# A change to a kernel

A Trainium2 kernel in raw Bass. Each change is traced through the code before it is run; then its result is given, and at the end why.

## The inputs

From the reference program:

~~~python
D_MODEL = 1024
BATCH = 1
SEQ = 256
DEPTH = 2
HEAD_DIM = 64
N_HEADS = D_MODEL // HEAD_DIM
ATTN_WIDTH = N_HEADS * HEAD_DIM
ATTN_SCALE = HEAD_DIM ** -0.5
N_MIXERS = 4
Q_BLOCK = 128
ROW_CHUNK = 128
REL_BUCKETS = 32
REL_MAX_DIST = 2048
DILATED_PAIRS = ((128, 1), (512, 4), (2048, 16))
SB_CLIP = 60.0
NSA_KV_HEADS = 4
NSA_GROUP = N_HEADS // NSA_KV_HEADS
NSA_KV_WIDTH = NSA_KV_HEADS * HEAD_DIM
NSA_CMP_LEN = 32
NSA_CMP_STRIDE = 16
NSA_CMP_HIDDEN = 256
NSA_SEL_BLOCK = 64
NSA_TOP_N = 16
NSA_WINDOW = 512
MOBA_BLOCK = 256
MOBA_TOP_K = 3
N_EXPERTS = 16
N_GROUPS = 4
EXPERTS_PER_GROUP = N_EXPERTS // N_GROUPS
MOE_TOP_K = 2
D_EXPERT = 256
MOE_BLOCK = 256
DEEPNORM_ALPHA = (2 * DEPTH) ** 0.25
DEEPNORM_BETA = (8 * DEPTH) ** -0.25
LN_EPS = 1e-5
NEG_INF = -1e30
FORCED_SCORE = 1e9
GROUP_HEADS = 4
GROUP_WIDTH = D_MODEL // N_GROUPS
HEAD_DIM_2 = GROUP_WIDTH // GROUP_HEADS
MIX_WIDTH = N_GROUPS * GROUP_WIDTH
CONV_WIDTH = 3
RWKV_DECAY_RANK = 64
RET_CHUNK = 128
def setup_inputs(seed=0):
    out = dict(first_inputs(seed))
    for name, value in second_inputs(seed + 1).items():
        if name != "x":
            out[name + "_2"] = value
    return out
def setup_inputs(seed=0):
    import zlib
    import numpy as np
    out = dict(_drawn_inputs(seed))
    spreads = {}
    factors = {'ffn1_norm_2': 3.624,
     'rwkv_w2_f_2': 8.0,
     'rwkv_w2_b_2': 8.0,
     'rwkv_a0_f_2': 4.785,
     'rwkv_a0_b_2': 4.973,
     'rwkv_a2_f_2': 4.368,
     'rwkv_a2_b_2': 4.38,
     'rwkv_k_k_2': 21.942,
     'rwkv_k_a_2': 5.891,
     'rwkv_lnx_g_2': 8.0,
     'rwkv_lnx_b_2': 30.454,
     'ret_gn_g_2': 7.527,
     'mla_q_a_norm_2': 8.0,
     'mla_kv_a_norm_2': 8.0,
     'ffn2_norm_2': 5.382,
     'final_norm_2': 8.29}
    for name, (base, spread) in spreads.items():
        noise = np.random.default_rng([zlib.crc32(name.encode()), seed]).standard_normal(out[name].shape)
        drawn = base * np.exp(spread * noise) if base else spread * noise
        out[name] = jnp.asarray(drawn.astype(out[name].dtype))
    for name, factor in factors.items():
        out[name] = (out[name] * factor).astype(out[name].dtype)
    return out
~~~

## The kernel

This version passes the check below. Parts that the changes do not touch are left out, as marked.

~~~python
from contextlib import ExitStack
import concourse.bass as bass
import numpy as np
from concourse import mybir
F32 = mybir.dt.float32
F32R = mybir.dt.float32r
I32 = mybir.dt.int32
U32 = mybir.dt.uint32
ALU = mybir.AluOpType
ACT = mybir.ActivationFunctionType
AX_X = mybir.AxisListType.X
P = 128
SEQ = 256
TILES = SEQ // P
D = 1024
KC = D // P
HD = 64
HEADS = 16
PAIRS = HEADS // 2
GROUPS = 3
# ... lines 21 to 28 left out
UNIT = 3 * KC * P
SLOTS = 4
# ... lines 31 to 49 left out
def constants():
    r, c = np.arange(P)[:, None], np.arange(P)[None, :]
    out = {"ident": (r == c) * 1.0, "flip": (r + c == P - 1) * 1.0}
    def turn(half, lo, hi):
# ... lines 54 to 61 left out
    out["turn_ret"] = turn(32, 0, 128)
    out["turn_mla"] = turn(16, 64, 96)
# ... lines 64 to 91 left out
    out["hot"] = hot.reshape(P, -1)
    pick = np.zeros((P, EXPERTS, P))
    pick[np.arange(EXPERTS), np.arange(EXPERTS), :] = 1.0
    out["pick"] = pick.reshape(P, -1)
    lower4 = np.tril(np.ones((4, 4)), -1)
    out["before"] = np.tile(lower4.reshape(1, 16), (P, 1))
# ... lines 98 to 101 left out
def layout(inputs):
    f = {k: np.asarray(v) for k, v in inputs.items()}
    def rows(w):
        return w.reshape(-1, P, w.shape[-1]).transpose(1, 0, 2)
    def glu(gate, up, down):
        n = gate.shape[1] // P
        g = gate.reshape(KC, P, n, P).transpose(2, 1, 0, 3).reshape(n, P, -1)
        u = up.reshape(KC, P, n, P).transpose(2, 1, 0, 3).reshape(n, P, -1)
        return np.concatenate([g, u, down.reshape(n, P, D)], 2)
# ... lines 111 to 117 stand in the diff
    out["proj_w"] = np.stack([rows(w)[:, order].reshape(P, 4, 2 * D).transpose(1, 0, 2)
                              for w, order in ((f["dil_w_out"][0], range(KC)), (f["sb_w_out"][0], range(KC)),
                                               (f["w_out_2"][0], mixers), (f["w_out_2"][1], mixers))])
    moe = []
    for l in range(DEPTH):
        g = f["exp_w_gate"][l].transpose(1, 0, 2).reshape(D, -1)
        u = f["exp_w_up"][l].transpose(1, 0, 2).reshape(D, -1)
        moe.append(glu(g, u, f["exp_w_down"][l].reshape(-1, D)))
# ... lines 126 to 129 left out
    for l in range(DEPTH):
        w = f["w_in_2"][l]
        cut = np.cumsum([256] * 6 + [64, 64, 64, 64, 128] + [256] * 4 + [384, 160])[:-1]
        (cx, cb, cc, r, k, v, wdf, wdb, adf, adb, gd, rq, rk, rv, rg, qa, kva) = np.split(w, cut, axis=1)
        z64 = np.zeros((D, 64), np.float32)
        kr = np.concatenate([z64, kva[:, 128:], np.zeros((D, 32), np.float32)], 1)
        u = np.concatenate([cx, cb, cc, rq, rk, rv, rg, qa, kva[:, :128], kr, r, k, v, wdf, wdb, adf, adb, gd,
                            np.zeros((D, 256), np.float32)], 1)
        mix.append(u.reshape(KC, P, U_CHUNKS // 3, 3 * P).transpose(2, 1, 0, 3).reshape(U_CHUNKS // 3, P, UNIT))
        qb = f["mla_q_b_2"][l].reshape(384, 4, 96)
        qb = np.concatenate([qb, np.zeros((384, 4, 32), np.float32)], 2).reshape(384, 512)
        kvb = f["mla_kv_b_2"][l].reshape(P, 4, 128)
        small.append(np.concatenate([
            np.concatenate([f["rwkv_w2_f_2"][l], f["rwkv_w2_b_2"][l]], 0),
            np.concatenate([f["rwkv_a2_f_2"][l], f["rwkv_a2_b_2"][l]], 0),
            f["rwkv_g2_2"][l], rows(qb).reshape(P, -1),
            kvb[:, :, :64].reshape(P, 256), kvb[:, :, 64:].reshape(P, 256)], 1))
        col = lambda a: a.reshape(-1, P).T
        vec.append(np.concatenate([
# ... lines 149 to 151 left out
            col(f["rwkv_r_k_2"][l].reshape(-1)), col(f["rwkv_lnx_g_2"][l]), col(f["rwkv_lnx_b_2"][l]),
# ... lines 153 to 163 left out
class Ring:
    def __init__(self):
        self.count = [0] * SLOTS
        self.silent = [0] * SLOTS
        self.next = 0
        self.units = 0
    def take(self, n, parts=True):
        out = []
        self.units += n if parts else 0
# ... lines 173 to 177 left out
    def skip(self, slots, turns):
        for s in slots:
            self.count[s] += turns
def build_kernel(nc, d, out):
    ctx = ExitStack()
    consts = constants()
    with ctx:
# ... lines 185 to 189 left out
        def place(name, at, shape, dt=F32):
            return nc.alloc_sbuf_tensor_at(name, shape, dt, offset=base + 4 * at)
        n_tab = sum(consts[k].shape[1] for k in CONST_ORDER)
        plan, at = {}, 0
        for name, size in (("x", TILES * D), ("xT_hi", KC * SEQ), ("xT_lo", KC * SEQ), ("oT", KC * SEQ),
                           ("ring", SLOTS * UNIT), ("small", N_SMALL), ("rowv", 2 * D), ("zero", 256), ("stat", 32),
                           ("lead", 8), ("PC", 16), ("om", 8), ("scratch", 22016), ("vec", DEPTH * N_VEC + 4),
                           ("tab", n_tab)):
            plan[name] = at
            at += size
        x = place("x_rows", plan["x"], [P, TILES, D])
        xT_hi = place("xT_hi", plan["xT_hi"], [P, KC, SEQ], F32R)
        xT_lo = place("xT_lo", plan["xT_lo"], [P, KC, SEQ], F32R)
        oT = place("oT", plan["oT"], [P, KC, SEQ])
# ... lines 204 to 209 stand in the diff
        vec = place("vec", plan["vec"], [P, DEPTH, N_VEC])
        rowv = place("rowv", plan["rowv"], [P, 2, D])
        stat = place("stat", plan["stat"], [P, TILES, 16])
        lead = place("lead", plan["lead"], [P, TILES, 4])
        zero = place("zero", plan["zero"], [P, 512], mybir.dt.bfloat16)
        scratch = place("scratch", plan["scratch"], [P, 22016])
        psum = ctx.enter_context(nc.psum_tensor("psum", [P, 8, 512], F32))
        rel_dram = nc.dram_tensor("rel_dram", [HEADS, GROUPS * 3 * P], F32, kind="Internal").ap()
# ... lines 218 to 222 left out
        def carve(at, *shape):
            size = int(np.prod(shape))
            v = scratch[:, at:at + size]
# ... lines 226 to 232 left out
        glu_hi = place("glu_hi", plan["scratch"] + 2048, [P, SLOTS, SEQ], F32R)
        glu_lo = place("glu_lo", plan["scratch"] + 3072, [P, SLOTS, SEQ], F32R)
        hn = carve(4096, TILES, D)
        route_w = carve(4096, EXPERTS, SEQ)
        pick = early[:, 0:2048].rearrange("p (e n) -> p e n", e=EXPERTS)
        router_w = early[:, 2048:2176].rearrange("p (k e) -> p k e", k=KC)
# ... lines 239 to 243 left out
        xTr_hi = place("xTr_hi", plan["scratch"] + 5376, [P, KC, SEQ], F32R)
        xTr_lo = place("xTr_lo", plan["rowv"], [P, KC, SEQ], F32R)
        qk_sb = carve(0, 2, GROUPS, 2 * SEQ)
        v_sb = carve(3072, 2, GROUPS, TILES * P)
# ... lines 248 to 258 left out
        ring_full = [sem(f"ring_full{i}") for i in range(SLOTS)]
        ring_free = [sem(f"ring_free{i}") for i in range(SLOTS)]
        x_loaded, ident_loaded, tables_loaded = sem("x_loaded"), sem("ident_loaded"), sem("tables_loaded")
        early_loaded, router_loaded = sem("early_loaded"), sem("router_loaded")
# ... lines 263 to 270 left out
        high_ready, low_ready = sem("high_ready"), sem("low_ready")
# ... lines 272 to 277 left out
        qk_ready, qk_copied = sem("qk_ready"), sem("qk_copied")
        v_ready, v_copied = sem("v_ready"), sem("v_copied")
# ... lines 280 to 292 left out
        def load_units(sp, units, n, floats):
            r = sync_ring
# ... lines 295 to 297 left out
            def load(k, s, value, src):
                if not isinstance(value, int) or value > 0:
                    sp.wait_ge(ring_free[s], value)
                sp.dma_start(ring[:, s, 0:floats], src).then_inc(ring_full[s], 16)
            freed = lambda s: r.count[s] - r.silent[s]
            start = 1 if min(freed(s) for s in lanes) < 1 else 0
            for k in range(start * SLOTS):
                load(k, lanes[k], freed(lanes[k]), units[k])
                r.count[lanes[k]] += 1
            if turns - start > 1:
                with sp.Fori(0, turns - start) as i:
                    for k, s in enumerate(lanes):
                        src = units[bass.ds(i * SLOTS + (start * SLOTS + k), 1)].rearrange("o p n -> (o p) n")
                        load(k, s, i + freed(s), src)
                r.skip(lanes, turns - start)
                start = turns
            for k in range(start * SLOTS, n):
                s = lanes[k % SLOTS]
# ... lines 316 to 334 stand in the diff
            nc.tensor.matmul(dst, w_hi, m_lo, start=False, stop=False, **kw)
            return nc.tensor.matmul(dst, w_lo, m_hi, start=False, stop=stop, **kw)
        def act_split(j, i=0, floats=UNIT):
            s = (act_ring.next + j) % SLOTS
            nc.scalar.wait_ge(ring_full[s], i * 16 + 16 * (act_ring.count[s] + j // SLOTS + 1))
            nc.scalar.copy(ring_hi[:, s, 0:floats], ring[:, s, 0:floats]).then_inc(high_ready, 1)
        def dve_split(j, i=0, floats=UNIT):
            s = (dve_ring.next + j) % SLOTS
            nc.vector.wait_ge(high_ready, i * SLOTS + (dve_ring.units + j + 1))
            nc.vector.tensor_tensor(ring_lo[:, s, 0:floats], ring[:, s, 0:floats],
                                    ring_hi[:, s, 0:floats].bitcast(F32), ALU.subtract).then_inc(low_ready, 1)
# ... lines 346 to 358 left out
        def dve_norm(update, ln=False, rms=False, gain=None, turn=True, flip=False):
# ... lines 360 to 371 left out
            if ln:
# ... lines 373 to 382 left out
                for t in range(TILES):
                    v.scalar_tensor_tensor(out=x[:, t, :], in0=x[:, t, :], scalar=lead[:, t, 0:1],
                                           in1=rowv[:, 0, :], op0=ALU.subtract, op1=ALU.mult)
# ... lines 386 to 405 left out
            if not turn:
                v.drain()
                return
            for side in range(2 if flip else 1):
                x_hi, x_lo = ((xT_hi, xT_lo), (xTr_hi, xTr_lo))[side]
                for b in range(4):
                    u.turned += 1
                    v.wait_ge(turned_high, u.turned)
                    for c in range(2):
                        lo, hi = x_lo[:, 2 * b + c, :], x_hi[:, 2 * b + c, :].bitcast(F32)
                        src = psum[:, b, c * SEQ:(c + 1) * SEQ]
                        if gain is None:
                            last = v.tensor_tensor(lo, src, hi, ALU.subtract)
                        else:
                            last = v.scalar_tensor_tensor(out=lo, in0=src, scalar=gain[:, 2 * b + c:2 * b + c + 1],
                                                          in1=hi, op0=ALU.mult, op1=ALU.subtract)
                    last.then_inc(turned_used, 1)
        def act_norm(ln=False, rms=False, gain=None, turn=True, flip=False):
# ... lines 424 to 428 left out
            if rms:
                for t in range(TILES):
# ... lines 431 to 437 left out
                    nc.scalar.activation(lead[:, t, 2:3], lead[:, t, 0:1], ACT.Sqrt, bias=eps["rms"],
                                         scale=1.0 / D).then_inc(dev_ready, 1)
            if ln or rms:
                u.acc += 1
            for side in range((2 if flip else 1) if turn else 0):
                x_hi = (xT_hi, xTr_hi)[side]
                for b in range(4):
                    u.turned += 1
                    nc.scalar.wait_ge(turned, u.turned)
                    if gain is None:
                        last = nc.scalar.copy(x_hi[:, 2 * b:2 * b + 2, :].rearrange("p c n -> p (c n)"), psum[:, b, :])
# ... lines 449 to 456 left out
        def pe_turn(rows, flip=False, counted=True, warm=0):
            u = pe_u
            pe_warm(warm, 0)
            for side in range(2 if flip else 1):
                for t in range(TILES):
# ... lines 462 to 464 left out
                    for b in range(4):
                        if side and t == 0:
                            nc.tensor.wait_ge(turned_used, u.turned - 3 + b)
                        for c in range(2):
                            src = rows[:, t, (2 * b + c) * P:(2 * b + c + 1) * P]
                            dst = psum[:, b, c * SEQ + t * P:c * SEQ + (t + 1) * P]
                            if side:
                                dst = psum[:, b, c * SEQ + (1 - t) * P:c * SEQ + (2 - t) * P]
                                last = nc.tensor.matmul(dst, src, T["flip"], start=True, stop=True)
                            else:
                                last = nc.tensor.transpose(dst, src, T["ident"])
# ... lines 476 to 478 left out
        def pe_project(ready, value):
            nc.tensor.wait_ge(ready, value)
            for u, (s, _) in enumerate(pe_ring.take(4)):
                nc.tensor.wait_ge(low_ready, pe_ring.units - 3 + u)
# ... lines 483 to 485 left out
                for c in range(2):
                    k = 2 * u + c
                    for t in range(TILES):
                        tok = slice(t * P, (t + 1) * P)
                        for n in range(2):
                            cols = slice(c * D + n * 512, c * D + (n + 1) * 512)
                            last = products(psum[:, 4 + 2 * t + n, :], xT_hi[:, k, tok], xT_lo[:, k, tok],
                                            ring_hi[:, s, cols], ring_lo[:, s, cols],
                                            start=(k == 0), stop=(k == KC - 1))
# ... lines 495 to 497 left out
        def pe_project_some(slots, units, first=True, last_units=True, ready=None, value=0):
            for u in units:
                s, turn = slots[u]
                nc.tensor.wait_ge(ring_full[s], 16 * (turn + 1))
                if first and u == units[0]:
                    nc.tensor.wait_ge(acc_used, 2 * pe_u.acc)
                for c in range(2):
# ... lines 505 to 507 left out
                    for t in range(TILES):
                        for n in range(2):
                            last = nc.tensor.matmul(
                                psum[:, 4 + 2 * t + n, :], oT[:, k, t * P:(t + 1) * P],
                                ring[:, s, c * D + n * 512:c * D + (n + 1) * 512],
# ... lines 513 to 518 left out
        def act_output(u, ready, value):
            nc.scalar.wait_ge(ready, value)
            nc.scalar.copy(xT_hi[:, 2 * u:2 * u + 2, :], oT[:, 2 * u:2 * u + 2, :]).then_inc(o_high, 1)
            act_u.o += 1
        def dve_output(u):
            dve_u.o += 1
            nc.vector.wait_ge(o_high, dve_u.o)
            nc.vector.tensor_tensor(xT_lo[:, 2 * u:2 * u + 2, :], oT[:, 2 * u:2 * u + 2, :],
                                    xT_hi[:, 2 * u:2 * u + 2, :].bitcast(F32), ALU.subtract).then_inc(o_low, 1)
# ... lines 528 to 535 left out
        def pe_glu(chunks):
            base, s0, units = glu_done["pe"], pe_ring.next, pe_ring.units
            def gates(i, j):
                s = (s0 + j) % SLOTS
                nc.tensor.wait_ge(low_ready, i * SLOTS + (units + j + 1))
                for part in range(2):
                    for k in range(KC):
                        cols = slice(part * D + k * P, part * D + (k + 1) * P)
# ... lines 544 to 547 left out
            def down(i, j):
                s = (s0 + j) % SLOTS
                nc.tensor.wait_ge(hidden_ready, i * SLOTS + (base + j + 1))
                for t in range(TILES):
                    tok = slice(t * P, (t + 1) * P)
                    for h in range(2):
                        cols = slice(2 * D + h * 512, 2 * D + (h + 1) * 512)
                        last = products(psum[:, 4 + 2 * t + h, :], glu_hi[:, j % SLOTS, tok], glu_lo[:, j % SLOTS, tok],
                                        ring_hi[:, s, cols], ring_lo[:, s, cols],
# ... lines 557 to 571 left out
            pe_ring.take(chunks)
            pe_u.acc += 1
            glu_done["pe"] += chunks
        def act_glu(chunks, more=True):
# ... lines 576 to 585 left out
            act_ring.take(chunks)
            if more:
                act_split(0)
            silu(0, chunks - 1)
            if more:
                act_split(1)
            glu_done["act"] += chunks
        def dve_glu(chunks, weighted, more=True):
            base, v = glu_done["dve"], nc.vector
            def hidden(i, j):
# ... lines 596 to 599 left out
                if weighted:
                    w = route_w[:, bass.ds(i * (SLOTS // 2) + j // 2, 1), :].rearrange("p o n -> p (o n)")
# ... lines 602 to 605 left out
                v.tensor_tensor(glu_lo[:, b, :], glu_t[:, b, :], glu_hi[:, b, :].bitcast(F32), ALU.subtract)\
# ... lines 607 to 612 left out
            dve_ring.take(chunks)
            if more:
                dve_split(0)
            hidden(0, chunks - 1)
            if more:
# ... lines 618 to 636 left out
        def pe_router(l):
# ... lines 638 to 640 left out
            for t in range(TILES):
                for k in range(KC):
                    if t == 0 and k == 0:
                        nc.tensor.wait_ge(turned_used, pe_u.turned)
                    for part, half in enumerate((xT_hi, xT_lo)):
                        last = nc.tensor.matmul(psum[:, 0, t * EXPERTS:(t + 1) * EXPERTS],
                                                half[:, k, t * P:(t + 1) * P].bitcast(F32), router_w[:, k, :],
                                                start=(k == 0 and part == 0), stop=(k == KC - 1 and part == 1))
# ... lines 649 to 667 left out
        def dve_router(l):
# ... lines 669 to 685 left out
            v.tensor_tensor(later_ge, later_ge, later_gt, ALU.subtract)
# ... lines 687 to 696 left out
            v.tensor_tensor(g_ge, g_ge, g_gt, ALU.subtract)
# ... lines 698 to 727 left out
        def pe_rel_bias():
            nc.tensor.wait_ge(early_loaded, 48)
            nc.tensor.wait_ge(zero_ready, 1)
            for g in range(GROUPS):
                last = nc.tensor.matmul(psum[0:HEADS, 4 + g, 0:3 * P], rel_tab[0:BUCKETS + 1, :],
                                        hot[0:BUCKETS + 1, g * 3 * P:(g + 1) * 3 * P], start=True, stop=True)
# ... lines 734 to 759 stand in the diff
                if u == 0:
                    pe.wait_ge(qk_copied, 3 * p + 3)
                if u >= 2 or not isinstance(p, int) or p:
                    pe.wait_ge(max_ready, 4 * p + u - 1)
                for g in range(GROUPS):
# ... lines 765 to 768 left out
            def turn_probs(p, u, par):
                a, t = divmod(u, 2)
                pe.wait_ge(probs_ready, 4 * p + u + 1)
                for b in range(GROUPS * (t + 1)):
                    last = pe.transpose(psum[:, 5 + b // 4, b % 4 * P:(b % 4 + 1) * P],
                                        probs[:, a, (3 * t + b) * P:(3 * t + b + 1) * P], T["ident"])
                last.then_inc(probsT_ready, 1)
# ... lines 776 to 782 stand in the diff
                n = GROUPS * (t + 1)
                for b in range(n):
                    g, kt = divmod(b, t + 1)
                    last = pe.matmul(psum[a * HD:(a + 1) * HD, 7, t * P:(t + 1) * P],
                                     v_sb[:, par, g, kt * P + a * HD:kt * P + (a + 1) * HD],
                                     probsT[:, a, (3 * t + b) * P:(3 * t + b + 1) * P],
                                     start=(b == 0), stop=(b == n - 1))
# ... lines 790 to 809 stand in the diff
            with pe.Fori(1, PAIRS // 2 - 1) as i:
                body(i * 2, 0, True)
# ... lines 812 to 819 stand in the diff
            with engine.Fori(1, PAIRS // 2 - 1) as i:
                body(i * 2, 0, True, True)
                body(i * 2 + 1, 1, True, True)
            body(PAIRS - 2, 0, True, False)
            body(PAIRS - 1, 1, False, False)
        def unit_cols(t):
# ... lines 826 to 834 stand in the diff
                    v.wait_ge(bias_full[par], bias_count(p, par))
                v.wait_ge(scores_ready, 4 * p + u + 1)
                v.memset(soft[:, u, 3:4], 0.0)
                if t == 0:
                    src = psum[:, 4, 0:3 * P].rearrange("p (g c) -> p g c", g=GROUPS)
                    bias = bias_sb[:, par, a, :].rearrange("p (g c) -> p g c", g=GROUPS)[:, :, P:SEQ]
                else:
                    src = psum[:, 2:4, :].rearrange("p b c -> p (b c)")[:, 0:3 * SEQ]
                    bias = bias_sb[:, par, a, :]
                dst = probs[:, a, unit_cols(t)]
                if t == 0:
                    dst = dst.rearrange("p (g c) -> p g c", g=GROUPS)
                v.tensor_tensor_reduce(dst, src, bias, 0.125, NEG * 4, ALU.add, ALU.max, soft[:, u, 0:1])
                v.drain()
                v.tensor_scalar(soft[:, u, 1:2], soft[:, u, 0:1], -1.0, None, ALU.mult).then_inc(max_ready, 1)
            def normalise(p, u, par):
                a, t = divmod(u, 2)
                v.wait_ge(exp_ready, 4 * p + u + 1)
                v.reciprocal(soft[:, u, 3:4], soft[:, u, 2:3])
# ... lines 854 to 869 stand in the diff
                v.wait_ge(o_ready, p + 1)
                dst = oT[:, bass.ds(p, 1), :].rearrange("p o (t n) -> p (o t) n", t=TILES)
# ... lines 872 to 887 stand in the diff
                dve_output(u)
            dve_ring.take(4)
        def bias_count(p, par):
            if isinstance(p, int):
                return 32 * (p // 2 + 1)
            return p * 16 + (32 if par == 0 else 16)
        def act_dilated():
            act = nc.scalar
            def take_qk(p, g, par):
                act.wait_ge(qk_ready, 3 * p + g + 1)
                act.copy(qk_sb[:, par, g, 0:SEQ].rearrange("p (t n) -> p t n", t=TILES),
                         psum[:, 0, 0:SEQ].rearrange("p (t n) -> p t n", t=TILES)[:, :, ::-1])
                act.copy(qk_sb[:, par, g, SEQ:2 * SEQ], psum[:, 0, SEQ:2 * SEQ]).then_inc(qk_copied, 1)
            def exps(p, u, par):
                a, t = divmod(u, 2)
                act.wait_ge(max_ready, 4 * p + u + 1)
                act.activation(probs[:, a, unit_cols(t)], probs[:, a, unit_cols(t)], ACT.Exp,
                               bias=soft[:, u, 1:2], accum_out=soft[:, u, 2:3]).then_inc(exp_ready, 1)
            def take_probs(p, u, par):
                a, t = divmod(u, 2)
# ... lines 908 to 932 stand in the diff
                act_output(u, o_copied, PAIRS)
            act_ring.take(4)
        def pool_rows(n, rows=2):
            if n:
# ... lines 937 to 939 left out
        def pool_bias():
            pool = nc.gpsimd
            pool.wait_ge(rel_stored, 16)
            def load(p, par):
                for a in range(2):
                    src = bass.AP(tensor=rel_dram.tensor, offset=p * (2 * GROUPS * 3 * P) + a * GROUPS * 3 * P,
                                  ap=[[1, P], [3 * P, GROUPS], [1, SEQ]])
                    pool.dma_start(bias_sb[:, par, a, :].rearrange("p (g c) -> p g c", g=GROUPS), src)\
# ... lines 948 to 954 left out
        def pe_sticks():
            pe = nc.tensor
            units = pe_ring.units
            slots = pe_ring.take(PAIRS)[:SLOTS]
            def project_qk(p):
                s, _ = slots[p % SLOTS]
                pe.wait_ge(low_ready, units + p + 1)
                if not (isinstance(p, int) and p == 0):
                    pe.wait_ge(sb_qk_copied, p)
                for part, (hi, lo) in enumerate(((xT_hi, xT_lo), (xTr_hi, xTr_lo))):
                    for k in range(KC):
                        cols = slice(k * 384 + part * P, k * 384 + (part + 1) * P)
                        last = products(psum[:, 0, part * SEQ:(part + 1) * SEQ], ring_hi[:, s, cols],
                                        ring_lo[:, s, cols], hi[:, k, :], lo[:, k, :],
                                        start=(k == 0), stop=(k == KC - 1))
                last.then_inc(sb_qk_ready, 1)
            def project_v(p):
                s, _ = slots[p % SLOTS]
                if not (isinstance(p, int) and p == 0):
                    pe.wait_ge(sb_v_copied, p)
                for t in range(TILES):
                    for k in range(KC):
                        tok, cols = slice(t * P, (t + 1) * P), slice(k * 384 + 2 * P, k * 384 + 3 * P)
                        last = products(psum[:, 1, tok], xTr_hi[:, k, tok], xTr_lo[:, k, tok],
                                        ring_hi[:, s, cols], ring_lo[:, s, cols],
                                        start=(k == 0), stop=(k == KC - 1))
                last.then_inc(sb_v_ready, 1)
# ... lines 982 to 997 left out
            def weigh(p, a):
                par = p % 2
                if a == 0:
                    pe.wait_ge(sb_v_copied, p + 1)
                    if not isinstance(p, int) or p:
                        pe.wait_ge(sb_o_copied, p)
                pe.wait_ge(sb_aT_copied, p * 2 + (a + 1))
                for t, blocks in enumerate((((0, 1),), ((1, 0), (2, 1)))):
                    for n, (b, kt) in enumerate(blocks):
                        last = pe.matmul(psum[a * HD:(a + 1) * HD, 7, t * P:(t + 1) * P],
                                         sb_v[:, par, kt * P + a * HD:kt * P + (a + 1) * HD],
                                         sb_aT[:, a, b * P:(b + 1) * P], start=(n == 0), stop=(n == len(blocks) - 1))
                if a == 1:
                    last.then_inc(sb_o_ready, 1)
            pe.wait_ge(turned_used, pe_u.turned)
            project_qk(0)
            project_v(0)
            scores(0, 0); scores(0, 1)
            project_qk(1)
            project_v(1)
            for p in range(PAIRS):
# ... lines 1019 to 1021 left out
                if p + 2 < PAIRS:
                    project_qk(p + 2)
                weigh(p, 0); weigh(p, 1)
                if p + 2 < PAIRS:
                    project_v(p + 2)
        def dve_sticks():
            v = nc.vector
            def take_v(p, par):
                v.wait_ge(sb_v_ready, p + 1)
                v.tensor_copy(sb_v[:, par, :], psum[:, 1, 0:SEQ]).then_inc(sb_v_copied, 1)
# ... lines 1032 to 1043 left out
            def suffix(p, a):
# ... lines 1045 to 1053 left out
                v.tensor_tensor(sb_p[:, a, :], sb_z[:, a, :], sb_r[:, a, :], ALU.subtract).then_inc(sb_minus, 1)
# ... lines 1055 to 1058 left out
            def chain(p, low=None):
                clip(p, 0); clip(p, 1)
                if low is not None:
                    split(low)
                suffix(p, 0); suffix(p, 1); strict(p, 0); strict(p, 1)
            def split(u):
                dve_split(u, floats=UNIT if u < PAIRS else 2 * D)
            take_v(0, 0)
            chain(0, 2)
            take_v(1, 1)
            for p in range(PAIRS):
                if p + 1 < PAIRS:
                    chain(p + 1, p + 3)
                else:
                    split(p + 3)
# ... lines 1074 to 1077 left out
                if p + 2 < PAIRS:
                    take_v(p + 2, p % 2)
            dve_output(3)
            split(PAIRS + 3)
            dve_ring.take(PAIRS + 4)
        def act_sticks():
            act = nc.scalar
            def take_qk(p, par):
                act.wait_ge(sb_qk_ready, p + 1)
                act.copy(sb_qk[:, par, :], psum[:, 0, :]).then_inc(sb_qk_copied, 1)
# ... lines 1088 to 1101 left out
            def split(u):
                act_split(u, floats=UNIT if u < PAIRS else 2 * D)
            take_qk(0, 0)
            split(2)
            logs(0)
            take_qk(1, 1)
            weights(0)
            split(3)
            for p in range(PAIRS):
                if p + 1 < PAIRS:
                    logs(p + 1)
                for a in range(2):
                    act.wait_ge(sb_aT_ready, p * 2 + (a + 1))
                    act.copy(sb_aT[:, a, :], psum[:, 4 + a, 0:3 * P]).then_inc(sb_aT_copied, 1)
# ... lines 1116 to 1229 left out
        def pe_inputs(l):
            pe = nc.tensor
            def body(i, units, first, slots):
                for u in range(units):
                    s, turn = slots[u]
                    pe.wait_ge(low_ready, 4 * i + (base + first // 3 + u + 1))
                    for c in range(3):
# ... lines 1237 to 1241 left out
                        for k in range(KC):
                            cols = slice(k * 384 + c * P, k * 384 + (c + 1) * P)
# ... lines 1244 to 1256 left out
        def take_inputs(engine, copy, odd, copied, split, l):
            def body(i, n, first):
                for m in range(odd, n, 2):
# ... lines 1260 to 1262 left out
                    copy(dst, psum[:, m % 4, 0:SEQ]).then_inc(copied, 1)
# ... lines 1264 to 1357 left out
        def act_retention(l):
# ... lines 1359 to 1363 left out
            act.copy(rt_v.rearrange("p t n -> p (t n)"), psum[:, 2, :]).then_inc(rt_v_copied, 1)
# ... lines 1365 to 1418 left out
        def act_latent(l):
            act = nc.scalar
            act.wait_ge(ml_qkv, l + 1)
            act.copy(ml_q, psum[:, 4:6, :].rearrange("p b (h n) -> p (b h) n", h=2)).then_inc(ml_q_copied, 1)
# ... lines 1423 to 1429 left out
            for h in range(MIX_HEADS):
                act.wait_ge(ml_pT_ready, MIX_HEADS * l + h + 1)
                act.copy(ml_pT[:, h, :, :].rearrange("p k n -> p (k n)"), psum[:, h, :]).then_inc(ml_pT_copied, 1)
# ... lines 1433 to 1470 left out
        def pe_rwkv(l):
# ... lines 1472 to 1552 left out
            for s in range(4):
# ... lines 1554 to 1560 left out
                for dd, c4, t, o in cell(s):
                    tok = slice(o * HD, (o + 1) * HD)
# ... lines 1563 to 1573 left out
                for dd, c4, t, o in cell(s):
                    tok = slice(o * HD, (o + 1) * HD)
# ... lines 1576 to 1584 left out
                if s < 3:
                    for dd, c4, t, o in cell(s):
                        tok = slice(o * HD, (o + 1) * HD)
# ... lines 1588 to 1597 left out
                for dd, c4, t, o in cell(s):
                    tok = slice(o * HD, (o + 1) * HD)
# ... lines 1600 to 1619 left out
        def act_rwkv(l):
# ... lines 1621 to 1630 left out
            for dd in range(2):
                for c in range(2):
                    dp, src = 2 * dd + c, slice(c * SEQ, (c + 1) * SEQ)
# ... lines 1634 to 1654 left out
            for s in range(4):
                dd, c4, t, o = cell(s)[1]
                tok = slice(o * HD, (o + 1) * HD)
                act.wait_ge(rw_Gr, 4 * l + s + 1)
                act.copy(rw_G[tok, 2:4, :].rearrange("p d n -> p (d n)"), psum[tok, 0, 2 * P:4 * P]).then_inc(rw_Gc_a, 1)
                act.wait_ge(rw_Ur, 4 * l + s + 1)
                act.copy(rw_U[tok, 2:4, :].rearrange("p d n -> p (d n)"), psum[tok, 1, 2 * P:4 * P]).then_inc(rw_Uc_a, 1)
# ... lines 1662 to 1666 left out
        def dve_rwkv(l):
# ... lines 1668 to 1691 left out
            v.tensor_tensor(pr_lw, pr_L, pr_lw, ALU.subtract).then_inc(rw_L, 1)
# ... lines 1693 to 1752 left out
            for s in range(4):
                dd, c4, t, o = cell(s)[0]
                tok = slice(o * HD, (o + 1) * HD)
                v.wait_ge(rw_Gr, 4 * l + s + 1)
                v.tensor_copy(rw_G[tok, 0:2, :].rearrange("p d n -> p (d n)"), psum[tok, 0, 0:2 * P]).then_inc(rw_Gc_v, 1)
                v.wait_ge(rw_Ur, 4 * l + s + 1)
                v.tensor_copy(rw_U[tok, 0:2, :].rearrange("p d n -> p (d n)"), psum[tok, 1, 0:2 * P]).then_inc(rw_Uc_v, 1)
# ... lines 1760 to 1774 left out
                for dd, c4, t, o in cell(s):
                    dst = rw_y[:, :, c4 * CH:(c4 + 1) * CH]
                    src = psum[:, 2, 2 * dd * HD:(2 * dd + 2) * HD].rearrange("p (c n) -> p c n", c=2)
# ... lines 1778 to 1800 left out
        def sync_second_block(sp):
# ... lines 1802 to 1806 left out
            sp.wait_ge(final_ready, 1)
            sp.dma_start(out[0].rearrange("(t p) n -> p t n", p=P), hn).then_inc(stored, 16)
            sp.wait_ge(stored, 16)
# ... lines 1810 to 1878 left out
        def _(sp):
            sp.dma_start(x[:], d["x"].rearrange("(t p) n -> p t n", p=P)).then_inc(x_loaded, 16)
            sp.dma_start(tab[:, 0:P], d["tables"][:, 0:P]).then_inc(ident_loaded, 16)
# ... lines 1882 to 1976 left out
~~~

## The check

Each version is built for the chip and then run in the instruction-level simulator with its race detector on. The run must end, and the outputs must be finite and agree with the reference within bounds. A version can fail by a data race, a semaphore race, a deadlock, NaN or inf, wrong values, a read of memory that it has not written, or a refusal by the build. The simulator fills memory that was never written with NaN and refuses most reads of bytes that still belong to an earlier tile. The race detector takes semaphore waits and drains, with what follows from them, as order. Queue order serves between TensorE's matmuls and transposes, except in the row-tile case below; on another engine it does not order a compute instruction's write after an earlier compute instruction's read, whatever the distance. It also counts as data races, when nothing orders them, two engines on one PSUM bank and 32-partition quadrant, reads included; two matmuls from different row tiles of one tiling mode into one bank and quadrant; and two Pool instructions in which different Q7 cores both read or both write the same 16 partitions, the cores being counted from each operand's start partition. A wait on an engine's compute instruction covers its earlier compute instructions. Most reads of SBUF or PSUM bytes last written under another tensor's name are refused, padding included.

## Change 1, to the kernel above

~~~diff
--- before.py
+++ after.py
@@ -111,7 +111,8 @@
     out = {"x": f["x"][0], "rel_table": f["rel_table"], "router_b": f["router_b"],
            "router_w": rows(f["router_w"]), "positions": f["positions_2"].astype(np.int32)}
     w = f["dil_w_in"][0].reshape(KC, P, GROUPS, 3, PAIRS, P)
-    out["dil_w"] = w.transpose(4, 2, 1, 0, 3, 5).reshape(PAIRS, GROUPS, P, UNIT)
+    out["dil_qk"] = w[:, :, :, 0:2].transpose(4, 2, 1, 0, 3, 5).reshape(PAIRS, GROUPS, P, 2 * D)
+    out["dil_v"] = w[:, :, :, 2].transpose(3, 1, 0, 2, 4).reshape(PAIRS, P, UNIT)
     w = f["sb_w_in"][0].reshape(KC, P, 3, PAIRS, P)
     out["sb_w"] = w.transpose(3, 1, 0, 2, 4).reshape(PAIRS, P, UNIT)
     mixers = [0, 1, 4, 5, 6, 7, 2, 3]
@@ -204,6 +205,7 @@
         ring = place("ring", plan["ring"], [P, SLOTS, UNIT])
         ring_lo = place("ring_lo", plan["ring"], [P, SLOTS, UNIT], F32R)
         ring_hi = place("ring_hi", plan["scratch"] + 8192, [P, SLOTS, UNIT], F32R)
+        dil_hi = place("dil_hi", plan["scratch"] + 8192, [P, GROUPS * UNIT], F32R)
         tab = place("tab_sb", plan["tab"], [P, n_tab])
         small = place("small", plan["small"], [P, N_SMALL])
         early = place("early", plan["small"], [P, N_SMALL])
@@ -316,19 +318,33 @@
                 load(k, s, freed(s), units[k])
                 r.count[s] += 1
             r.next = (first + n) % SLOTS
+        DIL_V = GROUPS
         def load_dilated(sp):
-            for g in range(GROUPS):
-                sp.dma_start(ring[:, g, :], d["dil_w"][0, g]).then_inc(ring_full[g], 16)
+            for u in (0, DIL_V, 1, 2):
+                src = d["dil_v"][0] if u == DIL_V else d["dil_qk"][0, u]
+                sp.dma_start(ring[:, u, 0:unit_floats(u)], src).then_inc(ring_full[u], 16)
             with sp.Fori(1, PAIRS) as p:
-                for g in range(GROUPS):
-                    sp.wait_ge(v_copied, p * GROUPS + (g + 1 - GROUPS))
-                    src = d["dil_w"].rearrange("a g p n -> (a g) p n")[bass.ds(p * GROUPS + g, 1)]
-                    sp.dma_start(ring[:, g, :], src.rearrange("o p n -> (o p) n")).then_inc(ring_full[g], 16)
-            sync_ring.skip(range(GROUPS), PAIRS)
+                for u in (0, 1, DIL_V, 2):
+                    if u == DIL_V:
+                        sp.wait_ge(v_ready, p * TILES)
+                        src = d["dil_v"][bass.ds(p, 1)]
+                    else:
+                        sp.wait_ge(qk_ready, p * GROUPS + (u + 1 - GROUPS))
+                        src = d["dil_qk"].rearrange("a g p n -> (a g) p n")[bass.ds(p * GROUPS + u, 1)]
+                    sp.dma_start(ring[:, u, 0:unit_floats(u)], src.rearrange("o p n -> (o p) n"))\
+                      .then_inc(ring_full[u], 16)
+            sync_ring.skip(range(SLOTS), PAIRS)
             sp.dma_start(tab[:, P:], d["tables"][:, P:]).then_inc(tables_loaded, 16)
-            for g in range(GROUPS):
-                sync_ring.silent[g] = PAIRS
-            sp.wait_ge(v_copied, PAIRS * GROUPS)
+            for u in range(SLOTS):
+                sync_ring.silent[u] = PAIRS
+            sp.wait_ge(v_ready, PAIRS * TILES)
+            sp.wait_ge(qk_ready, PAIRS * GROUPS)
+        def unit_floats(u):
+            return UNIT if u == DIL_V else 2 * D
+        def unit_hi(u):
+            return dil_hi[:, u * 2 * D:u * 2 * D + unit_floats(u)]
+        def unit_turn(u):
+            return (0, 2, 3, 1)[u]
         sync_ring, pe_ring, act_ring, dve_ring = Ring(), Ring(), Ring(), Ring()
         def products(dst, w_hi, w_lo, m_hi, m_lo, start, stop, **kw):
             nc.tensor.matmul(dst, w_hi, m_hi, start=start, stop=False, **kw)
@@ -734,26 +750,27 @@
             last.then_inc(rel_ready, 1)
         def pe_dilated():
             pe = nc.tensor
-            def project_qk(p, g, par, turn):
-                pe.wait_ge(low_ready, 3 * p + (3 * turn + g + 1))
+            def project_qk(p, g):
+                pe.wait_ge(low_ready, SLOTS * p + (unit_turn(g) + 1))
                 if not (isinstance(p, int) and p == 0 and g == 0):
                     pe.wait_ge(qk_copied, 3 * p + g)
                 for part in range(2):
                     for k in range(KC):
-                        cols = slice(k * 384 + part * P, k * 384 + (part + 1) * P)
-                        last = products(psum[:, 0, part * SEQ:(part + 1) * SEQ], ring_hi[:, g, cols],
+                        cols = slice(k * SEQ + part * P, k * SEQ + (part + 1) * P)
+                        last = products(psum[:, 0, part * SEQ:(part + 1) * SEQ], unit_hi(g)[:, cols],
                                         ring_lo[:, g, cols], xT_hi[:, k, :], xT_lo[:, k, :],
                                         start=(k == 0), stop=(k == KC - 1))
                 last.then_inc(qk_ready, 1)
-            def project_v(p, g, par):
-                if not (isinstance(p, int) and p == 0 and g == 0):
-                    pe.wait_ge(v_copied, 3 * p + g)
-                for t in range(TILES):
-                    for k in range(KC):
-                        tok, cols = slice(t * P, (t + 1) * P), slice(k * 384 + 2 * P, k * 384 + 3 * P)
-                        last = products(psum[:, 1, tok], xT_hi[:, k, tok], xT_lo[:, k, tok],
-                                        ring_hi[:, g, cols], ring_lo[:, g, cols],
-                                        start=(k == 0), stop=(k == KC - 1))
+            def project_v(p, t):
+                if t == 0:
+                    pe.wait_ge(low_ready, SLOTS * p + (unit_turn(DIL_V) + 1))
+                if not (isinstance(p, int) and p == 0 and t == 0):
+                    pe.wait_ge(v_copied, TILES * p + t)
+                for k in range(KC):
+                    tok, cols = slice(t * P, (t + 1) * P), slice(k * GROUPS * P, (k + 1) * GROUPS * P)
+                    last = products(psum[:, 1, 0:GROUPS * P], xT_hi[:, k, tok], xT_lo[:, k, tok],
+                                    unit_hi(DIL_V)[:, cols], ring_lo[:, DIL_V, cols],
+                                    start=(k == 0), stop=(k == KC - 1))
                 last.then_inc(v_ready, 1)
             def scores(p, u, par):
                 a, t = divmod(u, 2)
@@ -776,7 +793,7 @@
             def weigh(p, u, par):
                 a, t = divmod(u, 2)
                 if u == 0:
-                    pe.wait_ge(v_copied, 3 * p + 3)
+                    pe.wait_ge(v_copied, TILES * p + TILES)
                     if not isinstance(p, int) or p:
                         pe.wait_ge(o_copied, p)
                 pe.wait_ge(probsT_copied, 4 * p + u + 1)
@@ -790,20 +807,20 @@
                 if u == 3:
                     last.then_inc(o_ready, 1)
             def body(p, par, more):
-                qk = lambda g: more and project_qk(p + 1, g, 1 - par, 0)
-                vv = lambda g: more and project_v(p + 1, g, 1 - par)
+                qk = lambda g: more and project_qk(p + 1, g)
+                vv = lambda t: more and project_v(p + 1, t)
                 scores(p, 0, par); scores(p, 1, par); qk(0)
                 turn_probs(p, 0, par); scores(p, 2, par); vv(0)
                 weigh(p, 0, par); turn_probs(p, 1, par); qk(1)
                 scores(p, 3, par); weigh(p, 1, par); turn_probs(p, 2, par); vv(1)
-                weigh(p, 2, par); qk(2)
-                turn_probs(p, 3, par); vv(2); weigh(p, 3, par)
+                weigh(p, 2, par); turn_probs(p, 3, par); qk(2); weigh(p, 3, par)
             pe.wait_ge(turned_used, pe_u.turned)
-            for g in range(GROUPS):
-                project_qk(0, g, 0, 0)
-                project_v(0, g, 0)
-                if g == 0:
-                    pe_rel_bias()
+            project_qk(0, 0)
+            pe_rel_bias()
+            project_v(0, 0)
+            project_v(0, 1)
+            project_qk(0, 1)
+            project_qk(0, 2)
             pe.wait_ge(rel_copied, 1)
             body(0, 0, True)
             body(1, 1, True)
@@ -812,8 +829,8 @@
                 body(i * 2 + 1, 1, True)
             body(PAIRS - 2, 0, True)
             body(PAIRS - 1, 1, False)
-            pe_ring.skip(range(GROUPS), PAIRS)
-            pe_ring.units += GROUPS * PAIRS
+            pe_ring.skip(range(SLOTS), PAIRS)
+            pe_ring.units += SLOTS * PAIRS
         def loop_pairs(engine, body):
             body(0, 0, True, True)
             body(1, 1, True, True)
@@ -826,9 +843,10 @@
             return slice(3 * P * t, 3 * P * t + GROUPS * width(t))
         def dve_dilated():
             v = nc.vector
-            def take_v(p, g, par):
-                v.wait_ge(v_ready, 3 * p + g + 1)
-                v.tensor_copy(v_sb[:, par, g, :], psum[:, 1, 0:SEQ]).then_inc(v_copied, 1)
+            def take_v(p, t, par):
+                v.wait_ge(v_ready, TILES * p + t + 1)
+                v.tensor_copy(v_sb[:, par, :, t * P:(t + 1) * P],
+                              psum[:, 1, 0:GROUPS * P].rearrange("p (g n) -> p g n", g=GROUPS)).then_inc(v_copied, 1)
             def biased_max(p, u, par):
                 a, t = divmod(u, 2)
                 if u == 0:
@@ -854,16 +872,18 @@
                 v.drain()
                 v.tensor_scalar(probs[:, a, unit_cols(t)], probs[:, a, unit_cols(t)], soft[:, u, 3:4], None,
                                 ALU.mult).then_inc(probs_ready, 1)
-            def split(p, g):
-                v.wait_ge(high_ready, 3 * p + (g + 1))
-                v.tensor_tensor(ring_lo[:, g, :], ring[:, g, :], ring_hi[:, g, :].bitcast(F32), ALU.subtract)\
+            def split(p, u):
+                n = unit_floats(u)
+                v.wait_ge(high_ready, SLOTS * p + (unit_turn(u) + 1))
+                v.tensor_tensor(ring_lo[:, u, 0:n], ring[:, u, 0:n], unit_hi(u).bitcast(F32), ALU.subtract)\
                  .then_inc(low_ready, 1)
             def body(p, par, more, more2):
-                vv = lambda g: more and take_v(p + 1, g, 1 - par)
+                vv = lambda t: more and take_v(p + 1, t, 1 - par)
                 biased_max(p, 0, par); biased_max(p, 1, par)
-                normalise(p, 0, par); normalise(p, 1, par); more and split(p + 1, 1)
-                biased_max(p, 2, par); vv(0); normalise(p, 2, par); more and split(p + 1, 2)
-                biased_max(p, 3, par); vv(1); normalise(p, 3, par); more2 and split(p + 2, 0); vv(2)
+                normalise(p, 0, par); normalise(p, 1, par); more and split(p + 1, DIL_V)
+                biased_max(p, 2, par); vv(0); normalise(p, 2, par); more and split(p + 1, 1)
+                biased_max(p, 3, par); vv(1); normalise(p, 3, par); more and split(p + 1, 2)
+                more2 and split(p + 2, 0)
                 if not more:
                     dve_split(0, floats=2 * D)
                     dve_output(0)
@@ -872,16 +892,17 @@
                 v.tensor_copy(dst, psum[:, 7, 0:SEQ].rearrange("p (t n) -> p t n", t=TILES)[:, :, ::-1])\
                  .then_inc(o_copied, 1)
             split(0, 0)
-            split(0, 1)
             v.wait_ge(rel_ready, 1)
             v.tensor_copy(rel_rows[0:HEADS, :].rearrange("p (g n) -> p g n", g=GROUPS),
                           psum[0:HEADS, 4:7, 0:3 * P]).then_inc(rel_copied, 1)
+            split(0, DIL_V)
+            split(0, 1)
+            take_v(0, 0, 0)
             split(0, 2)
-            for g in range(GROUPS):
-                take_v(0, g, 0)
+            take_v(0, 1, 0)
             split(1, 0)
-            dve_ring.skip(range(GROUPS), PAIRS)
-            dve_ring.units += GROUPS * PAIRS
+            dve_ring.skip(range(SLOTS), PAIRS)
+            dve_ring.units += SLOTS * PAIRS
             loop_pairs(v, body)
             for u in range(1, 4):
                 dve_split(u, floats=2 * D)
@@ -908,25 +929,30 @@
                 act.wait_ge(probsT_ready, 4 * p + u + 1)
                 src = psum[:, 5:7, :].rearrange("p b c -> p (b c)")[:, 0:GROUPS * width(t)]
                 act.copy(probsT[:, a, unit_cols(t)], src).then_inc(probsT_copied, 1)
-            def split(p, g):
-                act.wait_ge(ring_full[g], 16 * p + 16)
-                act.copy(ring_hi[:, g, :], ring[:, g, :]).then_inc(high_ready, 1)
+            def split(p, u):
+                n = unit_floats(u)
+                act.wait_ge(ring_full[u], 16 * p + 16)
+                act.copy(unit_hi(u), ring[:, u, 0:n]).then_inc(high_ready, 1)
             def body(p, par, more, more2):
                 qk = lambda g: more and take_qk(p + 1, g, 1 - par)
-                exps(p, 0, par); exps(p, 1, par); more and split(p + 1, 1); qk(0)
-                take_probs(p, 0, par); exps(p, 2, par); take_probs(p, 1, par); more and split(p + 1, 2); qk(1)
-                take_probs(p, 2, par); exps(p, 3, par); more2 and split(p + 2, 0); qk(2)
+                exps(p, 0, par); exps(p, 1, par); more and split(p + 1, DIL_V); qk(0)
+                take_probs(p, 0, par); exps(p, 2, par); take_probs(p, 1, par); more and split(p + 1, 1); qk(1)
+                take_probs(p, 2, par); exps(p, 3, par); more and split(p + 1, 2); more2 and split(p + 2, 0)
                 if not more:
                     act_split(0, floats=2 * D)
-                    act_output(0, v_copied, GROUPS * PAIRS)
+                    act_output(0, v_copied, TILES * PAIRS)
                 take_probs(p, 3, par)
-            for g in range(GROUPS):
-                split(0, g)
-            for g in range(GROUPS):
-                take_qk(0, g, 0)
+                qk(2)
+            split(0, 0)
+            split(0, DIL_V)
+            split(0, 1)
+            take_qk(0, 0, 0)
+            split(0, 2)
+            take_qk(0, 1, 0)
             split(1, 0)
-            act_ring.skip(range(GROUPS), PAIRS)
-            act_ring.units += GROUPS * PAIRS
+            take_qk(0, 2, 0)
+            act_ring.skip(range(SLOTS), PAIRS)
+            act_ring.units += SLOTS * PAIRS
             loop_pairs(act, body)
             for u in range(1, 4):
                 act_split(u, floats=2 * D)
~~~

### Trace

1. Hunks in order.
 - Layout: `dil_w` becomes `dil_qk` (PAIRS, GROUPS, P, 2048) and `dil_v` (PAIRS, P, 3072).
 - `dil_hi` of 9216 floats is placed at scratch+8192.
 - `load_dilated`: ring slots 0 to 3, `ring_full`, waits on `qk_ready` and `v_ready`; helpers `unit_floats`, `unit_hi`, `unit_turn`.
 - PE: `project_qk` takes 256-column steps; `project_v(p, t)` covers all groups, 384 columns of bank 1; new order and ring counts; `weigh` waits on the new `v_copied` count.
 - DVE: `take_v` per token tile, `split`, new order.
 - ACT: `split`, new order, `take_qk(.., 2)` moved last, `act_output` bound.

2. Layout. `w[:, :, :, 0:2]` has axes (KC, P, G, 2, PAIRS, P); `transpose(4, 2, 1, 0, 3, 5)` gives (PAIRS, G, P, KC, 2, P). Column k\*256 + part\*128 matches `k * SEQ + part * P`. `w[:, :, :, 2]` becomes (PAIRS, P, KC, G, P), so k\*384 + g\*128 + n matches `k * GROUPS * P`. One matmul yields psum[token, g\*128+n]; `take_v` files it at `v_sb[:, par, g, t*P+n]`, which `weigh` reads at `kt * P + a * HD`. The values agree.

3. Space and names. `unit_hi` covers 0–2048, 2048–4096, 4096–6144 and, for V, 6144–9216, ending at scratch 17408. The old `ring_hi` slots 0 to 2 ended at the same place. ACT writes `dil_hi`, and DVE and PE read it under that name. Slot 3 of the ring is now busy: might another tensor lie there? The printed places show none besides the in-place `ring_lo`; the omitted placements are not guessed at.

4. Unit order. `unit_turn` is (0, 2, 3, 1), so the order is 0, V, 1, 2. ACT prologue: (0,0), (0,V), (0,1), (0,2), (1,0). Body p: (p+1,V), (p+1,1), (p+1,2), (p+2,0). DVE has the same order. Counts: `split(1, V)` waits `high_ready` 6, the sixth ACT split. Total is 5 + 6·4 + 3 = 32 = SLOTS\*PAIRS, so the following `dve_split(0)` waiting for 33 agrees.

5. Slot reuse. DMA of unit u at p waits `qk_ready` 3(p-1)+u+1, exactly `project_qk(p-1, u)`; at p=1, u=0 it is 1. V waits 2p, which is `project_v(p-1, 1)`. PE waited on `low_ready` before these matmuls, so the ACT read of `ring`, the DVE read and in-place `ring_lo` write are behind it too. Can ACT overwrite `dil_hi` while PE still reads it? Its `ring_full[u]` wait of 16p+16 follows that same DMA; closed. At most one DMA per `ring_full` is in flight, so the Trainium skill's DMA page warning on two in-flight transfers sharing one semaphore does not bite.

6. Bank 1. `project_v` writes 384 fp32, 1536 bytes, inside a 2 KiB bank; the Trainium skill's PSUM page sets one bank as the limit. Its first product at k=0 has start and the bank holds one group at a time. For t=0 PE waits `v_copied` 2p, for t=1 2p+1: each awaits the preceding DVE copy. DVE reads PSUM and writes SBUF, a legal three-dimensional copy. Bank 1 has no overlap of engines.

7. v_sb and qk_sb reuse. `take_v(p+1, 0)` writes parity 1-par, last read by `weigh(p-1, 3)`. `v_ready` for p+1 comes from PE in body p, after that matmul. The same ordering covers `take_qk`. `weigh(p, 0)` waits 2p+2, both tiles.

8. Deadlock, prologue. PE: qk(0,0) needs low 1; rel bias; v0 needs low 2; v1 needs low 2 and `v_copied` 1; qk1 needs low 3 and `qk_copied` 1; qk2 needs low 4 and `qk_copied` 2. DVE: split 0, rel copy, V, 1, take_v0, split 2, take_v1, split(1,0). ACT: splits 0, V, 1, take 0, split 2, take 1, split(1,0), take 2. ACT's split(1,0) needs the DMA gated on qk(0,0), already done. Each wait is met by something earlier.

9. Deadlock, a middle body p. PE: scores 0, 1, qk0, turn 0, scores 2, v0, weigh 0, turn 1, qk1, scores 3, weigh 1, turn 2, v1, weigh 2, turn 3, qk2, weigh 3.
 - v0 needs DVE split V, which follows normalise 1 and ACT split V; its DMA needs only projections of pair p, finished in body p-1.
 - qk1 needs DVE split 1, after normalise 2; that needs exps 2, which ACT issues after probs 0, before probs 1. ACT's take 0 is earlier.
 - DVE max 3 needs scores 3, after qk1; split 1 precedes it. v1 needs `v_copied` from tile 0, earlier. turn 3 needs normalise 3, after take_v 1; PE issues v1 before turn 3.
 - qk2 needs DVE split 2 after normalise 3, and ACT take 1. weigh 3 needs ACT probs 3, which follows split(p+2,0); its DMA waits on qk(p+1,0), early in this body, with V(p+1) and 2(p+1) ahead of it on the queue already releasable. ACT's take 2 comes after probs 3, while PE does not need it until the next scores.
 No cycle appears.

10. Banks 5 and 6 under the moved `turn_probs(p, 3)`: it still follows weigh 2, whose `probsT_copied` 4p+3 wait covers ACT's reading. Bank 0 stays guarded by `qk_copied` 3p+g.

11. Tail. Last projection is now qk(7,2), after v(7,1). `act_output(0, v_copied, 16)` overwrites `xT_hi[:, 0:2]`: does `v_copied` 16 cover qk(7,2)? By itself no. ACT, however, passed `take_qk(7, 2)` at the end of body 6, waiting `qk_ready` 24, before body 7. `dve_output(0)` follows through `o_high`. The suspicion closes on the earlier wait.

12. Hand-over. SP waits `v_ready` 16 and `qk_ready` 24, then reloads. `ring_hi` slot 0 lies on unit 0, slot 1 spans units 1 and 2, slot 2 lies in V; both waits precede every `ring_full` of the reload, so writing them is ordered. All rings skip four slots by 8: `act_split(3)` awaits 16·9, slot 3 having had 8 loads. `silent` is 8 for all four, so `freed` is 0 as `load_units` expects.

13. Weighing. No fault is found in printed lines. The riskiest access is ACT's write of `xT_hi` in body 7 against qk(7,2), closed by `act.wait_ge(qk_ready, 3 * p + g + 1)` in body 6's final `qk(2)`. What remains is unseen placement around ring slot 3. The forecast is a pass.

Verdict before the run: it passes the check (chance of passing: 87 in 100).

### Result

The version passed the check. It also gave the right result on a Trainium2 chip.

## Why change 1 passed

A near version failed with a data race:

~~~text
RaceCondition: Single-core race (core 0)
WRITE(ring_hi_55) without proper synchronization with prior op WRITE(scratch_64) that updates early_loaded to 16, but this WRITE only waited on early_loaded >= 0. The prior op is SDMA packets on SWDGE queue 0 (qPoolDynamic) engines 0,1,2,3,4,5,6,7,8,9,10 (#0 on engine 0).
Prior Instruction I-599 :  PL DMACopy out=[dt.float32@scratch_64_set+19712:[[22016, 33], [1, 1152]]] in=[dt.float32@early_tables_set:[[3200, 33], [1, 1152]]] queue=qPoolDynamic mode=Copy oob_is_err=True cce_op=AluOpType.bypass single_packet=False ant_dge_precooked=False  update:S[early_loaded]+=16
[cut]
~~~

From that version to this one (the hunks that bear on the fault; 3 others are left out):

~~~diff
--- before.py
+++ after.py
@@ -206,4 +206,5 @@
         ring_lo = place("ring_lo", plan["ring"], [P, SLOTS, UNIT], F32R)
         ring_hi = place("ring_hi", plan["scratch"] + 8192, [P, SLOTS, UNIT], F32R)
+        dil_hi = place("dil_hi", plan["scratch"] + 8192, [P, GROUPS * UNIT], F32R)
         tab = place("tab_sb", plan["tab"], [P, n_tab])
         small = place("small", plan["small"], [P, N_SMALL])
@@ -341,4 +342,6 @@
         def unit_floats(u):
             return UNIT if u == DIL_V else 2 * D
+        def unit_hi(u):
+            return dil_hi[:, u * 2 * D:u * 2 * D + unit_floats(u)]
         def unit_turn(u):
             return (0, 2, 3, 1)[u]
@@ -930,5 +933,5 @@
                 n = unit_floats(u)
                 act.wait_ge(ring_full[u], 16 * p + 16)
-                act.copy(ring_hi[:, u, 0:n], ring[:, u, 0:n]).then_inc(high_ready, 1)
+                act.copy(unit_hi(u), ring[:, u, 0:n]).then_inc(high_ready, 1)
             def body(p, par, more, more2):
                 qk = lambda g: more and take_qk(p + 1, g, 1 - par)
~~~

The change gives V its own 3072-float unit. The place that could most easily break is where its high half lands in `scratch`. The near version wrote `ring_hi[:, u, 0:n]`: for `DIL_V` = 3 that starts at 8192 + 3·3072 = 17408 and ends at 20480. The message's Pool DMA fills 33 rows of 1152 floats from 19712 to 20864, an early table (likely `hot`, by its shape). The ranges share 19712 to 20480, 768 floats. ACT waited only on `ring_full`, so nothing ordered its copy after that load: "this WRITE only waited on early_loaded >= 0". The cut message does not print the second instruction; in the dilated code shown only this ACT copy of the V unit writes `ring_hi` that far, since the `act_split` calls there, with `floats=2 * D`, end at 19456 in slot 3.

Here `dil_hi` is `[P, GROUPS * UNIT]`, and `unit_hi(u)` starts at `u * 2 * D`. Units occupy 8192–10240, 10240–12288, 12288–14336 and 14336–17408. The end, 17408, is where the old slots 0 to 2 ended, so the table at 19712 is untouched and no `early_loaded` wait is needed on ACT. The deciding rule, from the message and the check, is that a DMA's write and a compute write to the same bytes need an order from semaphore waits or drains, with what follows from them. Reuse of the packed units is ordered through the `qk_ready` and `v_ready` waits before each reload, then `ring_full`.

The trace in hindsight. The forecast was right. Step 3 decided it: the packed units end at scratch 17408, where the old `ring_hi` slots 0 to 2 ended, so no new scratch is touched. It did not see that an early table load begins at 19712, within reach of a fourth full slot; step 13 ranked the `xT_hi` overwrite as riskier. Steps 3 and 13 left open, on left-out placements, whether something shares ring slot 3; the result settles that for the simulator's check, and the chip run gave the right result.

To carry over. When a loop starts using one more slot of a buffer overlaid on shared scratch, compute the new end address and compare it with the old end; bytes beyond it may still be receiving a load on which the new writer never waits.
